# A change to a kernel

A Trainium2 kernel in Tile for eight cores. Each change is traced through the code before it is run; then its result is given, and at the end why.

## The inputs

From the reference program:

~~~python
D_MODEL = 1024
BATCH = 1
SEQ = 512
DEPTH = 2
GRID_W = 64
CTX_LEN = 256
HEAD_DIM = 64
NA_HEADS = 8
NA_WIDTH = NA_HEADS * HEAD_DIM
WIN_R = 8
WIN_C = 16
GQA_Q_HEADS = 8
GQA_KV_HEADS = 2
GQA_GROUP = GQA_Q_HEADS // GQA_KV_HEADS
GQA_WIDTH = GQA_Q_HEADS * HEAD_DIM
GQA_KV_WIDTH = GQA_KV_HEADS * HEAD_DIM
Q_BLOCK = 128
ROPE_THETA = 10000.0
ROT_AXIS = HEAD_DIM // 2
EPS = 1e-6
SPLIT_SIZES = (NA_WIDTH, NA_WIDTH, GQA_KV_WIDTH, GQA_KV_WIDTH,
               NA_WIDTH, GQA_WIDTH, NA_WIDTH, GQA_WIDTH, D_MODEL, D_MODEL)
KV_COLS = 2 * NA_WIDTH + 2 * GQA_KV_WIDTH
IN_COLS = sum(SPLIT_SIZES)
kernel_name = "hybrid_na_gqa_prefix_dit"
_drawn_inputs = setup_float32
def setup_float32(seed: int = 0) -> dict:
    key = jax.random.key(0)
    ks = jax.random.split(key, 16)
    f32 = jnp.float32
    nrm = lambda k, shape, s: jax.random.normal(k, shape, f32) * s
    return {
        "x": nrm(ks[0], (BATCH, SEQ, D_MODEL), 1.0),
        "c": nrm(ks[1], (BATCH, D_MODEL), 1.0),
        "ctx": nrm(ks[2], (BATCH, CTX_LEN, D_MODEL), 1.0),
        "c_ctx": nrm(ks[3], (D_MODEL,), 1.0),
        "w_ada": nrm(ks[4], (DEPTH, D_MODEL, 3 * D_MODEL), D_MODEL ** -0.5),
        "b_ada": nrm(ks[5], (DEPTH, 3 * D_MODEL), 0.02),
        "norm_g": 1.0 + nrm(ks[6], (DEPTH, D_MODEL), 0.05),
        "w_in": nrm(ks[7], (DEPTH, D_MODEL, IN_COLS), D_MODEL ** -0.5),
        "q_norm_a": 1.0 + nrm(ks[8], (DEPTH, HEAD_DIM), 0.05),
        "k_norm_a": 1.0 + nrm(ks[9], (DEPTH, HEAD_DIM), 0.05),
        "q_norm_b": 1.0 + nrm(ks[10], (DEPTH, HEAD_DIM), 0.05),
        "k_norm_b": 1.0 + nrm(ks[11], (DEPTH, HEAD_DIM), 0.05),
        "rpb": nrm(ks[12], (DEPTH, NA_HEADS, 2 * WIN_R - 1, 2 * WIN_C - 1), 0.1),
        "w_o_a": nrm(ks[13], (DEPTH, NA_WIDTH, D_MODEL), NA_WIDTH ** -0.5),
        "w_o_b": nrm(ks[14], (DEPTH, GQA_WIDTH, D_MODEL), GQA_WIDTH ** -0.5),
        "w_out": nrm(ks[15], (DEPTH, D_MODEL, D_MODEL), D_MODEL ** -0.5),
    }
def setup_float32(seed=0):
    import zlib
    import numpy as np
    out = dict(_drawn_inputs(seed))
    spreads = {}
    factors = {'b_ada': 3.645,
     'norm_g': 3.98,
     'q_norm_a': 8.0,
     'k_norm_a': 8.0,
     'q_norm_b': 8.0,
     'k_norm_b': 8.0,
     'rpb': 8.0}
    for name, (base, spread) in spreads.items():
        noise = np.random.default_rng([zlib.crc32(name.encode()), seed]).standard_normal(out[name].shape)
        drawn = base * np.exp(spread * noise) if base else spread * noise
        out[name] = __import__('jax').numpy.asarray(drawn.astype(out[name].dtype))
    for name, factor in factors.items():
        out[name] = (out[name] * factor).astype(out[name].dtype)
    return out
def setup_inputs():
    return {k: jnp.asarray(v).astype(jnp.bfloat16) for k, v in setup_float32(0).items()}
~~~

## The kernel

This version passes the check below.

~~~python
import numpy as np
import ml_dtypes
import concourse.tile as tile
import concourse.bass as bass
from concourse import mybir
AF = mybir.ActivationFunctionType
OP = mybir.AluOpType
AX = mybir.AxisListType
BF, F32, F32R, F16 = mybir.dt.bfloat16, mybir.dt.float32, mybir.dt.float32r, mybir.dt.float16
ALL = ("core_a", "core_b", "hbm")
G = [list(range(8))]
SL = [(0, 3), (1, 5), (3, 7), (5, 8)]
XL = [(0, 4), (0, 6), (2, 8), (4, 8)]
XO = [0, 4, 10, 16]
NEG = -1e30
LO, HI, FULL = slice(0, 64), slice(64, 128), slice(0, 128)
def input_shard_spec():
    return {
        "ctx": (None, ALL, None),
        "w_ada": (None, None, ALL),
        "b_ada": (None, ALL),
        "rpb": (None, ALL, None, None),
    }
def _tables():
    cst = np.zeros((128, 512), np.float32)
    cst[:, 0:128] = np.eye(128)
    cst[:, 128:256] = 1.0 / 1024
    cst[0:64, 256:320] = 1.0 / 64
    cst[64:128, 320:384] = 1.0 / 64
    cst[0:64, 384:448] = np.eye(64)
    for h in range(2):
        for a in range(2):
            for j in range(16):
                cst[64 + a * 32 + h * 16 + j, 384 + 64 + h * 32 + a * 16 + j] = 1.0
    cst = cst.astype(ml_dtypes.bfloat16)
    inv = 1.0 / (10000.0 ** (np.arange(16, dtype=np.float32) / 16))
    rope = np.ones((64, 2, 72), np.float32)
    for a, sl in enumerate((slice(0, 8), slice(8, 72))):
        ang = np.arange(sl.stop - sl.start, dtype=np.float32)[None] * inv[:, None].astype(np.float32)
        for h in range(2):
            s = slice(h * 32 + a * 16, h * 32 + a * 16 + 16)
            rope[s, 0, sl] = np.cos(ang)
            rope[s, 1, sl] = np.sin(ang) if h == 0 else -np.sin(ang)
    p = np.arange(128)
    kc0 = (p // 64) * 8 + p % 8
    mask = np.full((128, 20, 8), NEG, np.float32)
    for kt in range(4):
        for s in range(*XL[kt]):
            qc = s * 8 + np.arange(8)
            cs = np.clip(qc - 8, 0, 48)
            kc = 16 * kt + kc0
            ok = (kc[:, None] >= cs[None]) & (kc[:, None] < cs[None] + 16)
            mask[:, XO[kt] + s - XL[kt][0], :] = np.where(ok, 0.0, NEG)
    return cst, rope, mask.reshape(128, 160).astype(ml_dtypes.bfloat16)
def kernel(tc, ins, outs):
    nc = tc.nc
    v, sc, gp, pe = nc.vector, nc.scalar, nc.gpsimd, nc.tensor
    out = outs[0]
    x, c, ctx, c_ctx = ins["x"], ins["c"], ins["ctx"], ins["c_ctx"]
    w_ada, b_ada, norm_g, w_in = ins["w_ada"], ins["b_ada"], ins["norm_g"], ins["w_in"]
    pid = nc.partition_id()
    cst_np, rope_np, mask_np = _tables()
    cst_d = nc.inline_tensor(cst_np, name="cst_d")
    rope_d = nc.inline_tensor(rope_np, name="rope_d")
    mask_d = nc.inline_tensor(mask_np, name="mask_d")
    zero_d = nc.inline_tensor(np.zeros((2, 512), ml_dtypes.bfloat16), name="zero_d")
    rscr = nc.dram_tensor("rscr", (2, 512), BF, kind="Internal")
    escr = nc.dram_tensor("escr", (2, 16, 15, 32), BF, kind="Internal")
    with tc.sbuf_pool(name="sb", bufs=1) as sb, tc.psum_pool(name="ps", bufs=1) as psp, \
            tc.manual_schedule():
        sc.preload_act_table_set("natural_log_exp_and_others")
        PS = psp.tile([128, 4096], F32, name="PS")
        def B(i):
            return PS[:, 512 * i:512 * i + 512]
        def T(shape, dt, name):
            return sb.tile(shape, dt, name=name)
        cv2 = T([128, 2, 8], BF, "cv2")
        wada = T([128, 2, 8, 384], BF, "wada")
        wsrc = w_ada.rearrange("l (p k) c -> l p k c", p=128)
        cst = T([128, 512], BF, "cst")
        rows = T([32, 128], BF, "rows")
        rows2 = T([4, 128], BF, "rows2")
        xn = T([64, 1024], BF, "xn")
        cn = T([32, 1024], BF, "cn")
        nc.sync.dma_start(out=cv2[:, 0, :], in_=c[0, :].rearrange("(p k) -> p k", p=128))
        nc.scalar.dma_start(out=cv2[:, 1, :], in_=c_ctx[:].rearrange("(p k) -> p k", p=128))
        nc.sync.dma_start(out=wada[:, 0, 0:4], in_=wsrc[0, :, 0:4])
        nc.sync.dma_start(out=wada[:, 0, 4:8], in_=wsrc[0, :, 4:8])
        warm_ = T([128, 512], F16, "pt0")
        v.memset(warm_[:], 0.0)
        v.memset(rows[:], 0.0)
        nc.scalar.dma_start(out=cst[:], in_=cst_d[:, :])
        nc.scalar.dma_start(out=rows[16:22, :], in_=b_ada[:, :].flatten().rearrange("(r p) -> r p", p=128))
        nc.scalar.dma_start(out=rows[0:16, :], in_=norm_g[:, :].flatten().rearrange("(r p) -> r p", p=128))
        nc.sync.dma_start(out=xn[:], in_=x[0].rearrange("(r c) d -> r c d", c=64)[:, bass.ds(pid * 8, 8), :])
        WC = {n: T([128, 8, w], BF, "WC" + n) for n, w in (("k", 128), ("q", 128), ("v", 128), ("z", 128), ("g", 256))}
        WF = {n: T([128, 8, w], F32R, "WF" + n) for n, w in (("k", 128), ("q", 128), ("v", 128), ("z", 128), ("g", 256))}
        WO = T([128, 8, 1024], BF, "WO")
        WOUT = T([128, 8, 1024], BF, "WOUT")
        COLS = {"k": [(0, 1, 64), (1024, 4, 64)], "q": [(1280, 1, 64), (1792, 1, 64)],
                "v": [(512, 1, 64), (1152, 4, 64)], "z": [(2304, 1, 64), (2816, 1, 64)],
                "g": [(3328, 1, 128), (4352, 1, 128)]}
        def load_win(l, names):
            for nm in names:
                for i, (base, div, n) in enumerate(COLS[nm]):
                    off = (pid // div if div > 1 else pid) * n + base
                    nc.sync.dma_start(out=WC[nm][:, :, i * n:i * n + n],
                                      in_=w_in[l, :, bass.ds(off, n)].rearrange("(k p) c -> p k c", p=128))
        def conv(nm, e):
            if nm in "kq":
                e.tensor_copy(WF[nm][:, :, 0:64], WC[nm][:, :, 0:64])
                for h in range(2):
                    e.tensor_copy(WF[nm][:, :, 64 + 32 * h:96 + 32 * h].rearrange("p k (a j) -> p k a j", a=2),
                                  WC[nm][:, :, 64:128].rearrange("p k (a h j) -> p k h a j", a=2, h=2)[:, :, h])
            else:
                e.tensor_copy(WF[nm][:], WC[nm][:])
        def load_wo(l):
            for i in range(2):
                hs = slice(4 * i, 4 * i + 4)
                nc.sync.dma_start(out=WO[0:64, hs], in_=ins["w_o_a"][l].rearrange("(h p) c -> p h c", p=64)[:, hs])
                nc.sync.dma_start(out=WO[64:128, hs], in_=ins["w_o_b"][l].rearrange("(h p) c -> p h c", p=64)[:, hs])
        def load_wout(l):
            for i in range(4):
                hs = slice(2 * i, 2 * i + 2)
                nc.sync.dma_start(out=WOUT[:, hs], in_=ins["w_out"][l].rearrange("(k p) c -> p k c", p=128)[:, hs])
        nc.sync.dma_start(out=cn[:], in_=ctx[0])
        for r0, nm in ((0, "q_norm_"), (2, "k_norm_")):
            for i in range(2):
                nc.sync.dma_start(out=rows2[r0:r0 + 2, 64 * i:64 * i + 64], in_=ins[nm + "ab"[i]][:, :])
        load_win(0, "kq")
        mask = T([128, 20, 8], BF, "mask")
        TB = [T([128, 8, 32], BF, f"TB{l}") for l in range(2)]
        def load_tb(l):
            for g2 in range(2):
                nc.sync.dma_start(out=TB[l][g2 * 64:g2 * 64 + 64].rearrange("p a b -> p (a b)"),
                                  in_=bass.AP(escr, (l * 16 + g2 * 8) * 480, [[32, 8], [480, 8], [1, 256]]))
        cf = T([128, 128], F32R, "cf")
        eps = T([128, 1], F32, "eps")
        vec = T([128, 32], F32, "vec")
        qkv = T([128, 4], F32, "qkv")
        rope = T([128, 2, 72], F32, "rope")
        rg = T([128, 2, 2, 8], F32, "rg")
        XT = T([128, 8, 96], F32, "XT")
        XG = T([128, 8, 96], F32, "XG")
        c35 = T([128, 1], F32, "c35")
        QA, KA, QB, KB = (T([128, 768], F32R, n) for n in ("QA", "KA", "QB", "KB"))
        VA = T([128, 6, 128], F16, "VA")
        VB = T([128, 6, 128], F16, "VB")
        BIAS = T([128, 20, 8, 8], BF, "BIAS")
        MOD = [T([128, 8, 6], F32, f"MOD{l}") for l in range(2)]
        HF = [T([128, 8 * n, 8], F32R, f"HF{n}") for n in (64, 32)]
        AT = [T([128, 8, 96], F16, f"AT{l}") for l in range(2)]
        TG = [T([128, 8, 2, 96], F16, f"TG{l}") for l in range(2)]
        OUT_ = T([128, 8, 512], BF, "OUT")
        OUT = [OUT_[64 * i:64 * i + 64] for i in range(2)]
        hv = [HF[q][:].rearrange("p (R t) b -> p R t b", R=8) for q in range(2)]
        ident, on1024, bd64 = cst[:, 0:128], cst[:, 128:256], cf[:]
        zt = T([128, 768], F32, "zt")
        rt = T([128, 2, 2, 512], F32, "rt")
        sq = T([128, 8, 96], BF, "sq")
        rs = T([128, 96], F32, "rs")
        ht = zt[:].rearrange("p (b t) -> p b t", b=8)
        hf = [T([128, n, 8], F32R, f"hf{n}") for n in (64, 32)]
        sqk = [T([128, 512], F32R, f"sqk{i}") for i in range(2)]
        rq = [T([128, 512], F32, f"rq{i}") for i in range(2)]
        pt = [warm_] + [T([128, 512], F16, f"pt{i}") for i in range(1, 6)]
        mm_ = T([128, 4], F32, "mm_")
        ma, mb, mc = (T([128, 4], BF, n) for n in ("ma", "mb", "mc"))
        mbc = T([128, 4], BF, "mbc")
        vt = T([128, 768], F16, "vt")
        sz = T([128, 768], F32, "sz")
        lnd = T([128, 768], F32, "lnd")
        t2 = [lnd[:, 0:512], zt[:, 0:512]]
        att = T([128, 768], F16, "att")
        tg = [T([128, 8, 2, n], F16, f"tg{n}") for n in (64, 32)]
        sg = [T([128, 512], F32, f"sg{i}") for i in range(2)]
        t1 = [t[:] for t in sg]
        m1 = [T([128, 4, 96], F16, f"m1{i}") for i in range(2)]
        m2 = [T([128, 4, 96], F16, f"m2{i}") for i in range(2)]
        mg = T([128, 8, 96], F16, "mg")
        xf = T([128, 8, 64], BF, "xf")
        xo = sq[:].rearrange("p b t -> p (b t)")[:, 0:512]
        nc.gpsimd.dma_start(out=rscr[:, 8:473], in_=ins["rpb"][:, 0].rearrange("l a b -> l (a b)"))
        nc.gpsimd.dma_start(out=rscr[:, 0:8], in_=zero_d[:, 0:8])
        nc.gpsimd.dma_start(out=rscr[:, 473:512], in_=zero_d[:, 0:39])
        gp.memset(VA[:], 1.0)
        gp.memset(VB[:], 1.0)
        v.memset(sz[:], 0.0)
        v.memset(lnd[:], 1.0)
        for e, t, q in ((v, QA, HI), (v, QB, LO), (gp, KA, HI), (gp, KB, LO)):
            e.tensor_copy(t[q, :], sz[q, :])
        gp.memset(BIAS[:], NEG)
        cs_ = T([128, 2, 8], F32, "cs_")
        ce = T([128, 2, 8], F32, "ce")
        chl = T([128, 4, 8], F16, "chl")
        v.memset(eps[:], 1e-6)
        v.memset(c35[:], 35.0)
        v.tensor_scalar(cs_[:], cv2[:], -1.0, 80.0, op0=OP.mult, op1=OP.min)
        sc.activation(ce[:], cs_[:], AF.Exp)
        sc.activation(KA[64:65, :], lnd[64:65, :], AF.Copy)
        sc.activation(KB[0:1, :], lnd[0:1, :], AF.Copy)
        v.tensor_scalar(ce[:], ce[:], 1.0, None, op0=OP.add)
        v.reciprocal(ce[:], ce[:])
        v.tensor_tensor(out=cs_[:], in0=cv2[:], in1=ce[:], op=OP.mult)
        v.tensor_copy(chl[:, 0:2], cs_[:])
        v.tensor_tensor(out=chl[:, 2:4], in0=cs_[:], in1=chl[:, 0:2], op=OP.subtract)
        v.tensor_copy(cf[:], cst[:, 256:384])
        def warm(n, lhsT, rhs):
            w = B(3)
            for i in range(n):
                pe.matmul(w[:, 0:rhs.free_size()], lhsT=lhsT, rhs=rhs, start=True, stop=True)
        warm(11, warm_[:, 0:128], warm_[:])
        shared = [t[:] for t in MOD + HF + AT + TG + [OUT_]]
        with tc.collective(replica_groups=G, shared_outs=shared, sems=20) as cc:
            sems = iter(cc.sems)
            def bcast(dst, src, **kw):
                s = next(sems)
                inc = cc.remote_dma_broadcast_einops(dst, src, remote_sem=s, **kw)
                cc.wait_inc(s, inc, acquire=[dst])
            mods = {}
            def mod_part(l):
                mp = B(1)[:, 0:12].rearrange("p (b q) -> p b q", b=3)
                for b in range(3):
                    for k in range(8):
                        pe.matmul(mp[:, b], lhsT=wada[:, l, k, b * 128:b * 128 + 128], rhs=chl[:, :, k],
                                  start=(k == 0), stop=(k == 7))
                mm = T([128, 3, 4], F32, f"mm{l}")
                my = T([128, 3, 2], F32, f"my{l}")
                v.tensor_copy(mm[:], mp)
                v.tensor_tensor(out=my[:], in0=mm[:, :, 0:2], in1=mm[:, :, 2:4], op=OP.add)
                v.tensor_tensor(out=my[:], in0=my[:], in1=vec[:, 16 + 3 * l:19 + 3 * l].unsqueeze(2).to_broadcast([128, 3, 2]), op=OP.add)
                bcast(MOD[l][:], my[:].rearrange("p a b -> p (a b)"), repeat="R p f -> S p R f")
            def mod_use(l):
                md = MOD[l][:].rearrange("p r (b q) -> p (r b) q", q=2)
                gs = T([128, 8, 2], F32, f"gs{l}")
                v.scalar_tensor_tensor(gs[:], md[:, 8:16], 1.0, vec[:, 8 * l:8 * l + 8].unsqueeze(2).to_broadcast([128, 8, 2]), op0=OP.add, op1=OP.mult)
                gth = T([128, 8, 2], F32, f"gth{l}")
                v.tensor_scalar(gth[:], md[:, 16:24], 0.5, None, op0=OP.mult)
                mods[l] = (md[:, 0:8], gs, gth)
            vps = B(4)
            pe.matmul(vps[:, 0:32], lhsT=rows[:], rhs=ident[0:32, 0:32], start=True, stop=True)
            v.tensor_copy(vec[:], vps[:, 0:32])
            mod_part(0)
            for l in range(2):
                nc.sync.dma_start(out=escr[l], in_=bass.AP(rscr, l * 512, [[1, 16], [31, 15], [1, 32]]))
            load_win(0, "v")
            load_win(0, "z")
            nc.sync.dma_start(out=mask[:], in_=mask_d[:, :].rearrange("p (s c) -> p s c", c=8))
            load_tb(0)
            nc.sync.dma_start(out=rope[64:128], in_=rope_d[:, :, :])
            qb_ = T([128, 4], BF, "qb_")
            xps = PS[:, 2048:3072].rearrange("p (b t) -> p b t", b=8)
            for b in range(8):
                pe.matmul(xps[:, b, 0:64], lhsT=xn[:, b * 128:b * 128 + 128], rhs=ident[0:64, 0:64], start=True, stop=True)
            for b in range(8):
                pe.matmul(xps[:, b, 64:96], lhsT=cn[:, b * 128:b * 128 + 128], rhs=ident[0:32, 0:32], start=True, stop=True)
            for a, b in ((slice(0, 4), slice(4, 8)), (slice(4, 8), slice(0, 4))):
                sc.activation(sq[:, a], xps[:, a, 0:96], AF.Square)
                v.tensor_copy(XT[:, b], xps[:, b, 0:96])
            def make_qkv():
                pr = B(6)
                pe.matmul(pr[:, 0:4], lhsT=rows2[:], rhs=ident[0:4, 0:4], start=True, stop=True)
                v.tensor_copy(qb_[:], pr[:, 0:4])
                pr2 = B(7)
                pe.matmul(pr2[:, 0:4], lhsT=cst[:, 384:512], rhs=qb_[:], start=True, stop=True)
                v.tensor_scalar(qkv[:, 0:2], pr2[:, 0:2], 0.125, None, op0=OP.mult)
                v.tensor_copy(qkv[:, 2:4], pr2[:, 2:4])
            def scale_x(l, bs, q, e=v):
                s, n = (slice(64, 96), 32) if q else (slice(0, 64), 64)
                gs = mods[l][1]
                e.tensor_tensor(out=XG[:, bs, s], in0=XT[:, bs, s], in1=gs[:, bs, q:q + 1].to_broadcast([128, bs.stop - bs.start, n]), op=OP.mult)
            def norm_h(l):
                ms = B(1)
                for k in range(8):
                    pe.matmul(ms[:, 0:96], lhsT=on1024, rhs=sq[:, k], start=(k == 0), stop=(k == 7))
                sc.activation(rs[:], ms[:, 0:96], AF.Ln, bias=eps[:])
                sc.activation(rs[:], rs[:], AF.Exp, scale=-0.5)
                bc = lambda t, q, n: t[:, :, q:q + 1].to_broadcast([128, 8, n])
                if l == 0:
                    mod_use(0)
                    scale_x(0, slice(0, 8), 1)
                    scale_x(0, slice(0, 8), 0, gp)
                sh = mods[l][0]
                for q, t0, s in ((1, 0, slice(64, 96)), (0, 0, slice(0, 32)), (0, 32, slice(32, 64))):
                    d = hf[q][:, t0:t0 + 32].rearrange("p t b -> p b t")
                    v.tensor_tensor(out=ht[:, :, s], in0=XG[:, :, s], in1=rs[:, s].unsqueeze(1).to_broadcast([128, 8, 32]), op=OP.mult)
                    v.tensor_tensor(out=d, in0=ht[:, :, s], in1=bc(sh, q, 32), op=OP.add)
                bcast(hv[1].rearrange("p R t b -> p R (t b)"), hf[1][:].rearrange("p t b -> p (t b)"), repeat="R p f -> S p R f")
                for i in range(2):
                    ts = slice(32 * i, 32 * i + 32)
                    bcast(hv[0][:, :, ts].rearrange("p R t b -> p R (t b)"), hf[0][:, ts].rearrange("p t b -> p (t b)"), repeat="R p f -> S p R f")
                warm(20 if l else 14, on1024, sq[:].rearrange("p b t -> p (b t)")[:, 0:512])
            def bias_tables(l):
                for kt in range(4):
                    s0, s1 = SL[kt]
                    o = XO[kt] + s0 - XL[kt][0]
                    n = s1 - s0
                    hi = 32 - (s0 - (2 * kt - 1)) * 8
                    src = TB[l][:, ::-1, hi - 8 * n:hi][:, :, ::-1].rearrange("p r (s c) -> p s r c", c=8)
                    gp.tensor_tensor(out=BIAS[:, o:o + n], in0=src,
                                     in1=mask[:, o:o + n].unsqueeze(2).to_broadcast([128, n, 8, 8]), op=OP.add)
            for l in range(2):
                cq = l == 0
                xc = lambda t: t[:, 0:512].rearrange("p (R t) -> p R t", R=8)
                if l == 0:
                    conv("k", gp)
                    conv("q", gp)
                    norm_h(0)
                    conv("v", gp)
                    bias_tables(0)
                    conv("z", gp)
                    make_qkv()
                    sc.activation(WC["g"][0:1, 0, 0:1], HF[1][0:1, 0, 0:1].bitcast(F32), AF.Copy)
                    load_win(0, "g")
                    nc.sync.dma_start(out=wada[:, 1], in_=wsrc[1])
                    load_wo(0)
                    load_win(1, "kqvz")
                    load_wout(0)
                    load_tb(1)
                for j, gi in ((0, 2 + l), (1, l)):
                    v.tensor_scalar(rg[HI, j], rope[HI, :, 0:8], qkv[HI, gi:gi + 1], None, op0=OP.mult)
                    for a in range(2):
                        for i in range(2):
                            rr = rg[HI, j, a, 4 * i:4 * i + 4].unsqueeze(1).unsqueeze(3).to_broadcast([64, 8, 4, 8])
                            cc_ = rope[HI, a, 8:72].rearrange("p (s c) -> p s c", s=8).unsqueeze(2).to_broadcast([64, 8, 4, 8])
                            v.tensor_tensor(out=rt[HI, a, j, 256 * i:256 * i + 256].rearrange("p (s r c) -> p s r c", s=8, r=4),
                                            in0=rr, in1=cc_, op=OP.mult)
                def px(dst, nm, rhs, off=0):
                    for k in range(8):
                        pe.matmul(dst, lhsT=WF[nm][:, k, off:off + 128], rhs=rhs(k), start=(k == 0), stop=(k == 7))
                rc = lambda k: HF[1][:, :, k]
                rx = lambda i: (lambda k: hv[0][:, :, 32 * i:32 * i + 32, k])
                rfull = lambda k: HF[0][:, :, k]
                xi = lambda t, i: t.rearrange("p (R t) -> p R t", R=8)
                def kq(ps, rhs, q):
                    px(ps[:, 0:256], "k", rhs)
                    if q:
                        px(ps[:, 256:512], "q", rhs)
                def sumsq(n, i):
                    pe.matmul(B(5)[:, 0:n], lhsT=bd64, rhs=sqk[i % 2][:, 0:n], start=True, stop=True)
                    sc.activation(rq[i % 2][:, 0:n], B(5)[:, 0:n], AF.Ln, bias=eps[:])
                    sc.activation(rq[i % 2][:, 0:n], rq[i % 2][:, 0:n], AF.Exp, scale=-0.5)
                def square(ps, n, i):
                    sc.activation(sqk[i % 2][:, 0:n], ps[:, 0:n], AF.Square)
                KQ = ((KA, KB, 2 + l, slice(0, 256)), (QA, QB, l, slice(256, 512)))
                def scale(dst, ps, r, cols, gi, part):
                    v.scalar_tensor_tensor(dst, ps[part, cols], qkv[part, gi:gi + 1], r[part, cols], op0=OP.mult, op1=OP.mult)
                r8 = lambda t: t.rearrange("p (R t) -> p R t", R=8)
                def scale3(dst, ps, r, cols, gi, part):
                    v.scalar_tensor_tensor(dst, r8(ps[part, cols]), qkv[part, gi:gi + 1], r8(r[part, cols]), op0=OP.mult, op1=OP.mult)
                def chunk(t, i, part):
                    return t[part, 0:512].rearrange("p (R h t) -> p R h t", R=8, h=2)[:, :, i, :]
                def rope_b(i, ps, raw=None):
                    o2 = lambda t: t.rearrange("p (a t) -> p a t", a=2)
                    a, b = slice(64, 96), slice(96, 128)
                    tb = lambda f, s: rt[s, f, :, 256 * i:256 * i + 256]
                    v.tensor_tensor(out=o2(t1[i][HI]), in0=o2(ps[HI]), in1=tb(0, HI), op=OP.mult)
                    e, ps = (v, ps) if raw is None else (gp, raw)
                    e.tensor_tensor(out=o2(t2[i][a]), in0=o2(ps[b]), in1=tb(1, b), op=OP.mult)
                    e.tensor_tensor(out=o2(t2[i][b]), in0=o2(ps[a]), in1=tb(1, a), op=OP.mult)
                    gp.tensor_tensor(out=t1[i][HI], in0=t1[i][HI], in1=t2[i][HI], op=OP.add)
                def rope_s(i, r):
                    for TA, TB_, gi, cols in KQ:
                        gp.tensor_tensor(out=chunk(TB_, i, HI), in0=r8(t1[i][HI, cols]), in1=r8(r[HI, cols]), op=OP.mult)
                def pieces(nm, out_, rhs, off, ks):
                    for k in ks:
                        pe.matmul(out_, lhsT=WF[nm][:, k, off:off + 128], rhs=rhs(k), start=(k == 0), stop=(k == 7))
                def sig_a(ps, e):
                    sc.activation(e, ps, AF.Relu, bias=c35[:])
                def sig_b(e):
                    sc.activation(e, e, AF.Exp, scale=-1.0, bias=c35[:])
                    sc.activation(e, e, AF.Ln, bias=1.0)
                def sig_c(dst, e):
                    sc.activation(dst, e, AF.Exp, scale=-1.0)
                def mrow(b, row, cm, e=None):
                    mr = B(b)
                    for t, m in enumerate(cm):
                        pe.matmul(mr[0:1, t * 128:t * 128 + 128], lhsT=m, rhs=ident, start=True, stop=True)
                def max_a(qt, b):
                    ps = B(b)
                    ks = range(max(0, 2 * qt - 1), min(8, 2 * qt + 3))
                    n = len(ks) * 64
                    q = QA[0:64, qt * 128:qt * 128 + 128]
                    k0 = min(ks[0], 4)
                    w0 = 0 if qt else 256
                    win = lambda a, b: ps[:, w0 + (a - k0) * 64:w0 + (b - k0) * 64]
                    pe.matmul(ps[:, 256 - w0:512 - w0], lhsT=q, rhs=KA[0:64, 512:768], start=True, stop=True)
                    pe.matmul(win(k0, k0 + 4), lhsT=q, rhs=KA[0:64, k0 * 64:k0 * 64 + 256], start=True, stop=False)
                    for kt in range(max(0, qt - 1), min(4, qt + 2)):
                        a, b = max(2 * kt, ks[0]), min(2 * kt + 2, ks[-1] + 1)
                        o = XO[kt] + 2 * qt - XL[kt][0]
                        pe.matmul(win(a, b), lhsT=BIAS[:, o:o + 2].rearrange("p a b c -> p (a b c)"),
                                  rhs=ident[:, a * 64 - kt * 128:b * 64 - kt * 128], start=False, stop=(b > ks[-1]))
                    r0 = (ks[0] - k0) * 64
                    v.reduce_max(ma[:, qt:qt + 1], ps[:, r0:r0 + 256 + n], axis=AX.X)
                def max_b(t, b, pc_):
                    q = QB[64:128, t * 128:t * 128 + 128]
                    pe.matmul(pc_, lhsT=q, rhs=KB[64:128, 512:768], start=True, stop=True)
                    pe.matmul(B(b), lhsT=q, rhs=KB[64:128, 0:512], start=True, stop=True)
                    v.reduce_max(mb[:, t:t + 1], B(b), axis=AX.X)
                def max_bc(t, ps):
                    v.reduce_max(mbc[:, t:t + 2], ps.rearrange("p (t k) -> p t k", t=2), axis=AX.X)
                def max_c(i, TQ, TK, part, b):
                    for t in range(2):
                        pe.matmul(B(b)[:, 256 * t:256 * t + 256], lhsT=TQ[part, 512 + t * 128:640 + t * 128], rhs=TK[part, 512:768], start=True, stop=True)
                def max_cr(i, b):
                    v.reduce_max(mc[:, 2 * i:2 * i + 2], B(b).rearrange("p (t k) -> p t k", t=2), axis=AX.X)
                def probs(i, b, TQ, TK, kt, q0, q1, bias):
                    n = q1 - q0
                    qs = q0 if n >= 256 else min(q0, 256)
                    st = B(b)[:, q0 - qs:q0 - qs + n]
                    pe.matmul(B(b)[:, 0:max(n, 256)], lhsT=TK[:, kt * 128:kt * 128 + 128], rhs=TQ[:, qs:qs + max(n, 256)], start=True, stop=(bias is None))
                    if bias is not None:
                        pe.matmul(st, lhsT=ident, rhs=bias, start=False, stop=True)
                    sc.activation(pt[i][:, 0:n], st, AF.Exp)
                KTS = (4, 5, 0, 1, 2, 3)
                def pa(i, b):
                    kt = KTS[i]
                    if kt < 4:
                        s0, s1 = SL[kt]
                        o = XO[kt] + s0 - XL[kt][0]
                        probs(i, b, QA, KA, kt, s0 * 64, s1 * 64, BIAS[:, o:o + s1 - s0].rearrange("p a b c -> p (a b c)"))
                    else:
                        probs(i, b, QA, KA, kt, 0, 512, None)
                def pva(i):
                    kt = KTS[i]
                    s0, s1 = SL[kt] if kt < 4 else (0, 8)
                    pe.matmul(oa[:, s0 * 64:s1 * 64], lhsT=VA[:, kt], rhs=pt[i][:, 0:(s1 - s0) * 64], start=(i == 0), stop=(i == 5))
                def pb(i, b):
                    probs(i, b, QB, KB, KTS[i], 0, 512, None)
                def pvb(i):
                    pe.matmul(ob[:, 0:512], lhsT=VB[:, KTS[i]], rhs=pt[i][:], start=(i == 0), stop=(i == 5))
                def inv(o_, num, den, cols):
                    sc.activation(lnd[num, cols], o_[den], AF.Ln)
                    sc.activation(lnd[num, cols], lnd[num, cols], AF.Exp, scale=-1.0)
                def gate(o_, num, cols):
                    v.tensor_tensor(out=sz[num, cols], in0=sz[num, cols], in1=o_[num], op=OP.mult)
                def post(num, cols):
                    v.tensor_tensor(out=att[num, cols], in0=lnd[num, cols], in1=sz[num, cols], op=OP.mult)
                nz = 768 if cq else 512
                X, XC = slice(0, 512), slice(512, 768)
                pc, p0, p1 = B(4), B(6), B(7)
                nc_ = 512 if cq else 256
                vt_, zw = PS[:, 0:768], PS[:, 1024:1792]
                kq(pc, rc, cq)
                square(pc, nc_, 0)
                pieces("v", vt_[:, XC], rc, 0, range(0, 6))
                sumsq(nc_, 0)
                pieces("v", vt_[:, XC], rc, 0, range(6, 8))
                kq(p0, rx(0), True)
                square(p0, 512, 1)
                raw = XG[:].rearrange("p b t -> p (b t)")[:, 0:512]
                sc.activation(raw[HI], p0[HI], AF.Copy)
                for TA, TB_, gi, cols in KQ[:2 if cq else 1]:
                    scale(TA[LO, XC], pc, rq[0], cols, gi, LO)
                    scale(TB_[HI, XC], pc, rq[0], cols, gi, HI)
                if cq:
                    pieces("z", zw[:, XC], rc, 0, range(0, 5))
                sumsq(512, 1)
                rope_b(0, p0, raw)
                kq(p1, rx(1), True)
                square(p1, 512, 0)
                for TA, TB_, gi, cols in KQ:
                    scale3(chunk(TA, 0, LO), p0, rq[1], cols, gi, LO)
                rope_s(0, rq[1])
                if cq:
                    pieces("z", zw[:, XC], rc, 0, range(5, 8))
                pieces("z", zw[:, X], rfull, 0, range(0, 2 if cq else 3))
                sumsq(512, 0)
                rope_b(1, p1)
                pieces("z", zw[:, X], rfull, 0, range(2 if cq else 3, 8))
                for TA, TB_, gi, cols in KQ:
                    scale3(chunk(TA, 1, LO), p1, rq[0], cols, gi, LO)
                rope_s(1, rq[0])
                zr = XG[:].rearrange("p b t -> p (b t)")
                sig_a(zw[:, 0:nz], zr[:, 0:nz])
                sc.activation(sz[:, 0:nz], zr[:, 0:nz], AF.Exp, scale=-1.0, bias=c35[:])
                sc.activation(sz[:, 0:nz], sz[:, 0:nz], AF.Ln, bias=1.0)
                sc.activation(sz[:, 0:nz], sz[:, 0:nz], AF.Exp, scale=-1.0)
                if l == 0:
                    conv("g", gp)
                    load_win(1, "g")
                gp.tensor_scalar(zr[:, 0:nz], zr[:, 0:nz], -35.0, None, op0=OP.add)
                gp.tensor_tensor(out=sz[:, 0:nz], in0=sz[:, 0:nz], in1=zr[:, 0:nz], op=OP.mult)
                pieces("v", vt_[:, X], rfull, 0, range(0, 3))
                for t in range(4):
                    max_a(t, 4 + t)
                max_b(0, 4, B(2)[:, 0:256])
                pieces("v", vt_[:, X], rfull, 0, range(3, 5))
                max_b(1, 5, B(2)[:, 256:512])
                max_bc(0, B(2))
                pieces("v", vt_[:, X], rfull, 0, range(5, 7))
                mrow(7, None, [ma[:, t:t + 1] for t in range(4)])
                sc.activation(QA[64:65, X], B(7)[0:1, :], AF.Copy, scale=-1.0)
                max_b(2, 4, B(2)[:, 0:256])
                pieces("v", vt_[:, X], rfull, 0, range(7, 8))
                sc.activation(vt[:], vt_, AF.Copy)
                pa(0, 5)
                max_b(3, 6, B(2)[:, 256:512])
                max_bc(2, B(2))
                v.tensor_tensor(out=mb[:], in0=mb[:], in1=mbc[:], op=OP.max)
                pa(1, 7)
                vp = vt_.rearrange("p (t c) -> p t c", t=6)
                for t in range(6):
                    pe.matmul(vp[:, t], lhsT=vt[:, t * 128:t * 128 + 128], rhs=ident, start=True, stop=True)
                sc.activation(VA[:, :, 0:64], vp[:, :, 0:64], AF.Copy)
                sc.activation(VB[:, :, 64:128], vp[:, :, 64:128], AF.Copy)
                oa, ob, oc = B(0), B(2), B(1)
                pieces("g", B(3), rfull, 0, range(0, 2))
                pa(2, 4)
                pva(0)
                pa(3, 5)
                pva(1)
                mrow(6, None, [mb[:, t:t + 1] for t in range(4)])
                v.tensor_scalar(QB[0:1, X], B(6)[0:1, :], -1.0, None, op0=OP.mult)
                pa(4, 7)
                pva(2)
                pa(5, 4)
                pva(3)
                if cq:
                    max_c(0, QA, KA, LO, 5)
                    max_cr(0, 5)
                    max_c(1, QB, KB, HI, 7)
                    max_cr(1, 7)
                pva(4)
                pva(5)
                v.reciprocal(lnd[LO, X], oa[HI])
                pb(0, 6)
                pb(1, 4)
                pb(2, 5)
                if cq:
                    mrow(1, None, [mc[:, t:t + 1] for t in range(4)])
                    sc.activation(QA[64:65, XC], B(1)[0:1, 0:256], AF.Copy, scale=-1.0)
                pieces("g", B(3), rfull, 0, range(2, 4))
                pvb(0)
                pb(3, 7)
                if cq:
                    sc.activation(QB[0:1, XC], B(1)[0:1, 256:512], AF.Copy, scale=-1.0)
                pvb(1)
                pb(4, 6)
                pvb(2)
                pb(5, 4)
                pvb(3)
                if cq:
                    ptc = [T([128, 512], F16, f"ptc{i}") for i in range(2)]
                    for i, b in ((0, 5), (1, 7)):
                        for j, (TQ, TK) in enumerate(((QA, KA), (QB, KB))):
                            pe.matmul(B(b)[:, 256 * j:256 * j + 256], lhsT=TK[:, 512 + i * 128:640 + i * 128], rhs=TQ[:, XC], start=True, stop=True)
                pvb(4)
                pvb(5)
                gate(oa, LO, X)
                post(LO, X)
                sc.activation(lnd[HI, X], ob[LO], AF.Ln)
                gate(ob, HI, X)
                sc.activation(lnd[HI, X], lnd[HI, X], AF.Exp, scale=-1.0)
                post(HI, X)
                bcast(AT[l][:, :, 0:64], att[:, X].rearrange("p (s f) -> p s f", s=8), rearrange="R p S f -> S p R f")
                pieces("g", B(3), rfull, 0, range(4, 8))
                if cq:
                    for i, b in ((0, 5), (1, 7)):
                        sc.activation(ptc[i][:], B(b), AF.Exp)
                    for j, V_ in enumerate((VA, VB)):
                        for i in range(2):
                            pe.matmul(oc[:, 256 * j:256 * j + 256], lhsT=V_[:, 4 + i], rhs=ptc[i][:, 256 * j:256 * j + 256], start=(i == 0), stop=(i == 1))
                    inv(oc[:, 0:256], LO, HI, XC)
                    inv(oc[:, 256:512], HI, LO, XC)
                    gate(oc[:, 0:256], LO, XC)
                    gate(oc[:, 256:512], HI, XC)
                    post(LO, XC)
                    post(HI, XC)
                    bcast(AT[l][:, :, 64:96], att[:, XC].rearrange("p (s f) -> p s f", s=8), rearrange="R p S f -> S p R f")
                v3 = lambda t: t.rearrange("p (s f) -> p s f", s=8)
                sc.activation(tg[0][:, :, 0, :], v3(B(3)), AF.Tanh, scale=0.5)
                px(B(4), "g", rfull, 128)
                sc.activation(tg[0][:, :, 1, :], v3(B(4)), AF.Tanh, scale=0.5)
                bcast(TG[l][:, :, :, 0:64], tg[0][:], rearrange="R p S j f -> S p R j f")
                if cq:
                    for j in range(2):
                        px(B(6)[:, 256 * j:256 * j + 256], "g", rc, 128 * j)
                    sc.activation(tg[1][:].rearrange("p s j f -> p j s f"), B(6).rearrange("p (j s f) -> p j s f", j=2, s=8), AF.Tanh, scale=0.5)
                    bcast(TG[l][:, :, :, 64:96], tg[1][:], rearrange="R p S j f -> S p R j f")
                sc.preload_act_table_set("natural_log_exp_and_others")
                if l == 0:
                    mod_part(1)
                    for nm in "kqvz":
                        conv(nm, gp)
                    bias_tables(1)
                    conv("g", gp)
                n = 96 if cq else 64
                oo = [[B(b).rearrange("p (b t) -> p b t", b=4) for b in bs] for bs in ((5, 7), (4, 6))]
                for b in range(8):
                    for h in range(8):
                        for i, r in ((0, LO), (1, HI)):
                            pe.matmul(oo[b // 4][i][:, b % 4, 0:n], lhsT=WO[r, h, b * 128:b * 128 + 128], rhs=AT[l][r, h, 0:n], start=(h == 0), stop=(h == 7))
                    if b % 4 == 3:
                        i = b // 4
                        bs = slice(4 * i, 4 * i + 4)
                        v.scalar_tensor_tensor(m1[i][:, :, 0:n], TG[l][:, bs, 0, 0:n], 1.0, oo[i][0][:, :, 0:n], op0=OP.add, op1=OP.mult)
                        v.scalar_tensor_tensor(m2[i][:, :, 0:n], TG[l][:, bs, 1, 0:n], 1.0, oo[i][1][:, :, 0:n], op0=OP.add, op1=OP.mult)
                        v.tensor_tensor(out=mg[:, bs, 0:n], in0=m1[i][:, :, 0:n], in1=m2[i][:, :, 0:n], op=OP.add)
                gt = mods[l][2]
                if l == 0:
                    mod_use(1)
                for b in range(8):
                    ot = B((0, 1, 2, 3, 5, 7, 4, 6)[b])[:, 0:n]
                    for k in range(8):
                        pe.matmul(ot, lhsT=WOUT[:, k, b * 128:b * 128 + 128], rhs=mg[:, k, 0:n], start=(k == 0), stop=(k == 7))
                    for q, s in ((0, slice(0, 64)), (1, slice(64, 96)))[:2 if cq else 1]:
                        v.scalar_tensor_tensor(XT[:, b, s], ot[:, s], gt[:, b, q:q + 1], XT[:, b, s], op0=OP.mult, op1=OP.add)
                    if l == 0:
                        sc.activation(sq[:, b], XT[:, b], AF.Square)
                        if b % 4 == 3:
                            for q in range(2):
                                scale_x(1, slice(b - 3, b + 1), q)
                    else:
                        sc.activation(xf[:, b], XT[:, b, 0:64], AF.Copy)
                        if b % 4 == 3:
                            i = b // 4
                            fp = B(i)
                            for j in range(4):
                                pe.matmul(fp[64 * i:64 * i + 64, j * 128:j * 128 + 128], lhsT=xf[:, 4 * i + j], rhs=ident, start=True, stop=True)
                            v.tensor_copy(xo[64 * i:64 * i + 64], fp[64 * i:64 * i + 64, :])
                            bcast(OUT[i], xo[64 * i:64 * i + 64], repeat="R p f -> S p R f")
                if l == 0:
                    norm_h(1)
                    gp.tensor_copy(WO[0:1, 0, 0:1], HF[0][0:1, 511, 0:1].bitcast(F32))
                    load_wo(1)
                    load_wout(1)
        for i in range(2):
            ov = out[0, :, 512 * i:512 * i + 512].rearrange("(r s c) d -> r c s d", r=8, s=8)
            for r in range(8):
                (nc.sync if r % 2 else nc.scalar).dma_start(out=ov[r], in_=OUT[i][r * 8:r * 8 + 8])
~~~

## The check

Each version is built for the chip and then run in the instruction-level simulator with its race detector on. The run must end, and the outputs must be finite and agree with the reference within bounds. A version can fail by a data race, a semaphore race, a deadlock, NaN or inf, wrong values, a read of memory that it has not written, or a refusal by the build. The simulator fills memory that was never written with NaN and refuses most reads of bytes that still belong to an earlier tile. Tile gives a tile its slot at its first write; tiles of one tag take their slots in the order in which the code first writes them, while other ready work may be reordered; a deadlock over slots is found when the kernel is built.

## Change 1, to the kernel above

~~~diff
--- before.py
+++ after.py
@@ -51,7 +51,11 @@
             kc = 16 * kt + kc0
             ok = (kc[:, None] >= cs[None]) & (kc[:, None] < cs[None] + 16)
             mask[:, XO[kt] + s - XL[kt][0], :] = np.where(ok, 0.0, NEG)
-    return cst, rope, mask.reshape(128, 160).astype(ml_dtypes.bfloat16)
+    late = np.zeros((128, 704), ml_dtypes.bfloat16)
+    late[:, 0:256] = cst[:, 256:512]
+    late[:, 256:416] = mask.reshape(128, 160).astype(ml_dtypes.bfloat16)
+    late[64:128, 416:704] = rope.reshape(64, 144).view(ml_dtypes.bfloat16)
+    return np.ascontiguousarray(cst[:, 0:256]), late.view(np.float32)
 def kernel(tc, ins, outs):
     nc = tc.nc
     v, sc, gp, pe = nc.vector, nc.scalar, nc.gpsimd, nc.tensor
@@ -59,12 +63,11 @@
     x, c, ctx, c_ctx = ins["x"], ins["c"], ins["ctx"], ins["c_ctx"]
     w_ada, b_ada, norm_g, w_in = ins["w_ada"], ins["b_ada"], ins["norm_g"], ins["w_in"]
     pid = nc.partition_id()
-    cst_np, rope_np, mask_np = _tables()
+    cst_np, late_np = _tables()
     cst_d = nc.inline_tensor(cst_np, name="cst_d")
-    rope_d = nc.inline_tensor(rope_np, name="rope_d")
-    mask_d = nc.inline_tensor(mask_np, name="mask_d")
-    zero_d = nc.inline_tensor(np.zeros((2, 512), ml_dtypes.bfloat16), name="zero_d")
-    rscr = nc.dram_tensor("rscr", (2, 512), BF, kind="Internal")
+    late_d = nc.inline_tensor(late_np, name="late_d")
+    zero_d = nc.inline_tensor(np.zeros((3, 47), ml_dtypes.bfloat16), name="zero_d")
+    rscr = nc.dram_tensor("rscr", (1, 3 * 512), BF, kind="Internal")
     escr = nc.dram_tensor("escr", (2, 16, 15, 32), BF, kind="Internal")
     with tc.sbuf_pool(name="sb", bufs=1) as sb, tc.psum_pool(name="ps", bufs=1) as psp, \
             tc.manual_schedule():
@@ -77,7 +80,9 @@
         cv2 = T([128, 2, 8], BF, "cv2")
         wada = T([128, 2, 8, 384], BF, "wada")
         wsrc = w_ada.rearrange("l (p k) c -> l p k c", p=128)
-        cst = T([128, 512], BF, "cst")
+        cst = T([128, 256], BF, "cst")
+        latef = T([128, 352], F32, "late")
+        late = latef[:].bitcast(BF)
         rows = T([32, 128], BF, "rows")
         rows2 = T([4, 128], BF, "rows2")
         xn = T([64, 1024], BF, "xn")
@@ -87,11 +92,16 @@
         nc.sync.dma_start(out=wada[:, 0, 0:4], in_=wsrc[0, :, 0:4])
         nc.sync.dma_start(out=wada[:, 0, 4:8], in_=wsrc[0, :, 4:8])
         warm_ = T([128, 512], F16, "pt0")
+        v.memset(rows[:], 0.0)
         v.memset(warm_[:], 0.0)
-        v.memset(rows[:], 0.0)
+        gp.dma_start(out=rows[16:22, :], in_=b_ada[:, :].flatten().rearrange("(r p) -> r p", p=128))
+        gp.dma_start(out=rows[0:16, :], in_=norm_g[:, :].flatten().rearrange("(r p) -> r p", p=128))
+        gp.dma_start(out=bass.AP(rscr, 0, [[512, 3], [1, 47]]), in_=zero_d[:, :])
+        gp.dma_start(out=bass.AP(rscr, 47, [[512, 2], [1, 465]]), in_=ins["rpb"][:, 0].rearrange("l a b -> l (a b)"))
+        for r0, nm in ((0, "q_norm_"), (2, "k_norm_")):
+            for i in range(2):
+                gp.dma_start(out=rows2[r0:r0 + 2, 64 * i:64 * i + 64], in_=ins[nm + "ab"[i]][:, :])
         nc.scalar.dma_start(out=cst[:], in_=cst_d[:, :])
-        nc.scalar.dma_start(out=rows[16:22, :], in_=b_ada[:, :].flatten().rearrange("(r p) -> r p", p=128))
-        nc.scalar.dma_start(out=rows[0:16, :], in_=norm_g[:, :].flatten().rearrange("(r p) -> r p", p=128))
         nc.sync.dma_start(out=xn[:], in_=x[0].rearrange("(r c) d -> r c d", c=64)[:, bass.ds(pid * 8, 8), :])
         WC = {n: T([128, 8, w], BF, "WC" + n) for n, w in (("k", 128), ("q", 128), ("v", 128), ("z", 128), ("g", 256))}
         WF = {n: T([128, 8, w], F32R, "WF" + n) for n, w in (("k", 128), ("q", 128), ("v", 128), ("z", 128), ("g", 256))}
@@ -124,12 +134,11 @@
                 hs = slice(2 * i, 2 * i + 2)
                 nc.sync.dma_start(out=WOUT[:, hs], in_=ins["w_out"][l].rearrange("(k p) c -> p k c", p=128)[:, hs])
         nc.sync.dma_start(out=cn[:], in_=ctx[0])
-        for r0, nm in ((0, "q_norm_"), (2, "k_norm_")):
-            for i in range(2):
-                nc.sync.dma_start(out=rows2[r0:r0 + 2, 64 * i:64 * i + 64], in_=ins[nm + "ab"[i]][:, :])
         load_win(0, "kq")
-        mask = T([128, 20, 8], BF, "mask")
+        mask = late[:, 256:416].rearrange("p (s c) -> p s c", c=8)
         TB = [T([128, 8, 32], BF, f"TB{l}") for l in range(2)]
+        def load_escr(l):
+            nc.sync.dma_start(out=escr[l], in_=bass.AP(rscr, 39 + 512 * l, [[1, 16], [31, 15], [1, 32]]))
         def load_tb(l):
             for g2 in range(2):
                 nc.sync.dma_start(out=TB[l][g2 * 64:g2 * 64 + 64].rearrange("p a b -> p (a b)"),
@@ -138,7 +147,7 @@
         eps = T([128, 1], F32, "eps")
         vec = T([128, 32], F32, "vec")
         qkv = T([128, 4], F32, "qkv")
-        rope = T([128, 2, 72], F32, "rope")
+        rope = latef[:, 208:352].rearrange("p (f n) -> p f n", f=2)
         rg = T([128, 2, 2, 8], F32, "rg")
         XT = T([128, 8, 96], F32, "XT")
         XG = T([128, 8, 96], F32, "XG")
@@ -180,11 +189,6 @@
         mg = T([128, 8, 96], F16, "mg")
         xf = T([128, 8, 64], BF, "xf")
         xo = sq[:].rearrange("p b t -> p (b t)")[:, 0:512]
-        nc.gpsimd.dma_start(out=rscr[:, 8:473], in_=ins["rpb"][:, 0].rearrange("l a b -> l (a b)"))
-        nc.gpsimd.dma_start(out=rscr[:, 0:8], in_=zero_d[:, 0:8])
-        nc.gpsimd.dma_start(out=rscr[:, 473:512], in_=zero_d[:, 0:39])
-        gp.memset(VA[:], 1.0)
-        gp.memset(VB[:], 1.0)
         v.memset(sz[:], 0.0)
         v.memset(lnd[:], 1.0)
         for e, t, q in ((v, QA, HI), (v, QB, LO), (gp, KA, HI), (gp, KB, LO)):
@@ -204,11 +208,12 @@
         v.tensor_tensor(out=cs_[:], in0=cv2[:], in1=ce[:], op=OP.mult)
         v.tensor_copy(chl[:, 0:2], cs_[:])
         v.tensor_tensor(out=chl[:, 2:4], in0=cs_[:], in1=chl[:, 0:2], op=OP.subtract)
-        v.tensor_copy(cf[:], cst[:, 256:384])
         def warm(n, lhsT, rhs):
             w = B(3)
             for i in range(n):
                 pe.matmul(w[:, 0:rhs.free_size()], lhsT=lhsT, rhs=rhs, start=True, stop=True)
+        v.memset(VA[:], 1.0)
+        v.memset(VB[:], 1.0)
         warm(11, warm_[:, 0:128], warm_[:])
         shared = [t[:] for t in MOD + HF + AT + TG + [OUT_]]
         with tc.collective(replica_groups=G, shared_outs=shared, sems=20) as cc:
@@ -241,13 +246,10 @@
             pe.matmul(vps[:, 0:32], lhsT=rows[:], rhs=ident[0:32, 0:32], start=True, stop=True)
             v.tensor_copy(vec[:], vps[:, 0:32])
             mod_part(0)
-            for l in range(2):
-                nc.sync.dma_start(out=escr[l], in_=bass.AP(rscr, l * 512, [[1, 16], [31, 15], [1, 32]]))
-            load_win(0, "v")
-            load_win(0, "z")
-            nc.sync.dma_start(out=mask[:], in_=mask_d[:, :].rearrange("p (s c) -> p s c", c=8))
+            load_win(0, "vz")
+            load_escr(0)
+            nc.sync.dma_start(out=latef[:], in_=late_d[:, :])
             load_tb(0)
-            nc.sync.dma_start(out=rope[64:128], in_=rope_d[:, :, :])
             qb_ = T([128, 4], BF, "qb_")
             xps = PS[:, 2048:3072].rearrange("p (b t) -> p b t", b=8)
             for b in range(8):
@@ -258,11 +260,12 @@
                 sc.activation(sq[:, a], xps[:, a, 0:96], AF.Square)
                 v.tensor_copy(XT[:, b], xps[:, b, 0:96])
             def make_qkv():
+                v.tensor_copy(cf[:], late[:, 0:128])
                 pr = B(6)
                 pe.matmul(pr[:, 0:4], lhsT=rows2[:], rhs=ident[0:4, 0:4], start=True, stop=True)
                 v.tensor_copy(qb_[:], pr[:, 0:4])
                 pr2 = B(7)
-                pe.matmul(pr2[:, 0:4], lhsT=cst[:, 384:512], rhs=qb_[:], start=True, stop=True)
+                pe.matmul(pr2[:, 0:4], lhsT=late[:, 128:256], rhs=qb_[:], start=True, stop=True)
                 v.tensor_scalar(qkv[:, 0:2], pr2[:, 0:2], 0.125, None, op0=OP.mult)
                 v.tensor_copy(qkv[:, 2:4], pr2[:, 2:4])
             def scale_x(l, bs, q, e=v):
@@ -307,8 +310,8 @@
                     conv("q", gp)
                     norm_h(0)
                     conv("v", gp)
+                    conv("z", gp)
                     bias_tables(0)
-                    conv("z", gp)
                     make_qkv()
                     sc.activation(WC["g"][0:1, 0, 0:1], HF[1][0:1, 0, 0:1].bitcast(F32), AF.Copy)
                     load_win(0, "g")
@@ -316,6 +319,7 @@
                     load_wo(0)
                     load_win(1, "kqvz")
                     load_wout(0)
+                    load_escr(1)
                     load_tb(1)
                 for j, gi in ((0, 2 + l), (1, l)):
                     v.tensor_scalar(rg[HI, j], rope[HI, :, 0:8], qkv[HI, gi:gi + 1], None, op0=OP.mult)
~~~

### Trace

1. The diff, in order.
 - `_tables`: packs the upper half of `cst`, `mask` and `rope` into `late`, (128, 704) bf16, returned as (128, 352) float32. `cst` shrinks to 256 columns.
 - `kernel` head: `late_d` replaces `rope_d` and `mask_d`; `zero_d` becomes (3, 47); `rscr` becomes (1, 1536).
 - Tiles: `cst` [128, 256]; new `latef`, with `late` its bf16 view. `mask` and `rope` become views of it.
 - Early loads: `rows`, `rscr` and `rows2` DMAs go to the gpsimd queue near the top; the `rows` memset comes before that of `warm_`.
 - `load_escr(l)`: layer 0 before `load_tb(0)`, layer 1 before `load_tb(1)`.
 - `VA`/`VB` memsets go from gpsimd to vector; the `cf` copy moves into `make_qkv`.
 - `load_win(0, "vz")`; `conv("z", gp)` goes ahead of `bias_tables(0)`.

2. Host packing. `late[:, 0:256] = cst[:, 256:512]` runs after `cst` was cast to bfloat16, so the dtypes match. The mask takes 160 columns, 256 to 415. `rope.reshape(64, 144).view(bfloat16)` gives 288 columns, and 416 + 288 = 704. Viewing as float32 halves 704 to 352. Column 416 in bf16 is column 208 in float32, and `latef[:, 208:352]` is 144 = 2 × 72, laid out by `"p (f n) -> p f n"` with f=2 as before. Rope rows sit in partitions 64 to 127, where every reader uses `HI`. Could a pair of bf16 values form a float32 NaN? The top half fixes the exponent, and each stored bf16 (0, 1, 1/64, -1e30) is finite, so no. The DMA has no cast: float32 on both sides.

3. Index moves. Old `cst[:, 256:384]` (the 1/64 blocks) is now `late[:, 0:128]`, which `cf` copies. Old `cst[:, 384:512]` is `late[:, 128:256]`, used as `lhsT` with bf16 `qb_`. Both match. What remains of `cst` is read through `ident` (0:128) and `on1024` (128:256), both inside 256 columns. No other `cst` slice remains.

4. SBUF bytes per partition. Removed: 512 from `cst`, 320 from `mask`, 576 from `rope`, that is 1408. Added: 352 × 4 = 1408. All are multiples of 32 bytes, so the total does not change.

5. `rscr` contents. The zero write `[[512, 3], [1, 47]]` covers 0–46, 512–558, 1024–1070. The rpb write, offset 47, `[[512, 2], [1, 465]]`, covers 47–511 and 559–1023. The two are disjoint, and 0–1070 is complete. `load_escr(0)` reads from 39; its largest index is 39 + 15 + 14·31 + 31 = 519. `load_escr(1)` reads 551 to 1031. Neither reaches 1071.
 Values: formerly rpb sat 8 past the read base; now 47 − 39 = 8, and 559 − 551 = 8. After layer 0's last value at 511 the read meets zeros at 512–519; formerly index 473–480 also held zeros. For layer 1 the tail 1024–1031 is zero. The tables in `escr` are the same.

6. Who orders the `rscr` reads? The writes are on the gpsimd queue and the read on sync. The Trainium skill's DMA page says that DMAs are ordered only by a completion semaphore. Tile traces accesses and emits these waits; no raw semaphore was removed with the block. The writes now use hand-built APs of the same tensor handle that the read names, so overlap is found on one tensor. The interleaved spans may at worst cost an extra wait between zero and rpb writes. Nothing here leaves a pair unordered.

7. `escr`. One layer is 16·15·32 = 7680 elements. `load_tb(0)` with g2=0 ends at 7·32 + 7·480 + 255 = 3839, and with g2=1 it ends at 7679. So layer 0's readers never touch layer 1, which is written later. `load_tb(1)` starts at 7680 and is emitted straight after `load_escr(1)`, which writes that whole layer first.

8. Early gpsimd DMAs. `v.memset(rows[:], 0.0)` is emitted before the two `rows` DMAs, so they wait for it and land after it; rows 16–21 and 0–15 are disjoint. Rows 22–31 stay zero, hence finite in the `vps` matmul. The four `rows2` DMAs fill all 4 partitions and 128 columns before `make_qkv` reads them. They are plain bf16 copies, legal on this queue, and none touches PSUM. Does gpsimd block on something later? Its first wait is on the vector engine's first memset, which waits on nothing.

9. `late` writers and readers. The sole write is `nc.sync.dma_start(out=latef[:], in_=late_d[:, :])`, covering all 128 partitions. Readers are `bias_tables` (gpsimd), `make_qkv` (vector, then tensor) and the rope tables at each layer's head. All are emitted after that DMA, since `norm_h(0)` and the loop come later. The views are made before the first write, but they hold only an access pattern of the tile; no read happens then. The bitcast changes element width from 4 to 2 bytes: the last dimension is dense and starts at 0, so 352 becomes 704. The only earlier bitcast kept the width; no printed line forbids this one, though the builder's handling of it is not printed. That is a small remaining risk.

10. Operand legality. `mask` is bf16 at byte 512, 2-byte aligned. `rope` starts at byte 832, 4-byte aligned. `late[:, 128:256]` as `lhsT` is 128 × 128 bf16. The `cf` copy goes bf16 to F32R in SBUF, as it did. `rg`'s reads use rope and `qkv` both on partition 64, same quadrant.

11. `cf` moved. Its reader is `bd64` in `sumsq`, first called in layer 0's attention part, after `make_qkv`. The `warm` calls use `warm_` and `on1024`, not `bd64`. The write therefore precedes the read.

12. `VA`/`VB` memset on vector. Both are float16 SBUF tiles, 768 columns. They are emitted before `warm(11, ...)`; the first other write is the scalar copy into `VA[:, :, 0:64]`, much later, leaving columns 64:128 at 1.0 for the denominator. Tile orders that cross-engine write. The gpsimd copies to `KA`/`KB` keep their places.

13. Queue cycles. Sync now runs the v and z loads, `load_escr(0)` (waiting on early gpsimd DMAs), `latef`, `load_tb(0)`. None waits on a later instruction. On gpsimd, `conv("z")` waits on the z loads, already ahead of `load_escr(0)`; then `bias_tables(0)` waits on `latef` and `TB0`. Later, `load_win(1, "kqvz")` waits on layer 0's convs, all emitted earlier. For its data, `load_escr(1)` waits only on long-finished `rscr` writes. The vector queue waits in `make_qkv` for `latef`, whose DMA depends on no vector work beyond the first memsets. No cycle appears.

14. Collective. `shared`, `sems=20` and every `bcast` call are untouched, so remote increments and waits keep their counts.

15. Weighing. No fault was found. The riskiest new access is the mixed-width read of `late`, closed by the full write `out=latef[:]` ahead of every reader and by 416/2 = 208; next is the sliding `rscr` read, closed by indices 519 and 1031 falling in zeroed ranges. The forecast is that the version passes, the width-changing bitcast being the main residual doubt.

Verdict before the run: it passes the check (chance of passing: 90 in 100).

### Result

The version passed the check.

## Why change 1 passed

A near version produced NaN or inf:

~~~text
concourse.bass_interp.WorkerFailure: Worker process crashed during simulation: 1 (exit code 1), 2 (exit code 1), 3 (exit code 1), 4 (exit code 1), 5 (exit code 1), 6 (exit code 1), 7 (exit code 1), 8 (exit code 1)
Worker 1 raised bass_rust.NonfiniteError: late_d has 164 nan elements, 0.18199573863636362%
(The other workers' errors are in this exception's `raised`, and on stderr.)
~~~

From that version to this one:

~~~diff
--- before.py
+++ after.py
@@ -56,5 +56,5 @@
     late[:, 256:416] = mask.reshape(128, 160).astype(ml_dtypes.bfloat16)
     late[64:128, 416:704] = rope.reshape(64, 144).view(ml_dtypes.bfloat16)
-    return np.ascontiguousarray(cst[:, 0:256]), late
+    return np.ascontiguousarray(cst[:, 0:256]), late.view(np.float32)
 def kernel(tc, ins, outs):
     nc = tc.nc
@@ -82,5 +82,6 @@
         wsrc = w_ada.rearrange("l (p k) c -> l p k c", p=128)
         cst = T([128, 256], BF, "cst")
-        late = T([128, 704], BF, "late")
+        latef = T([128, 352], F32, "late")
+        late = latef[:].bitcast(BF)
         rows = T([32, 128], BF, "rows")
         rows2 = T([4, 128], BF, "rows2")
@@ -147,5 +148,5 @@
         vec = T([128, 32], F32, "vec")
         qkv = T([128, 4], F32, "qkv")
-        rope = late[:, 416:704].bitcast(F32).rearrange("p (f n) -> p f n", f=2)
+        rope = latef[:, 208:352].rearrange("p (f n) -> p f n", f=2)
         rg = T([128, 2, 2, 8], F32, "rg")
         XT = T([128, 8, 96], F32, "XT")
@@ -248,5 +249,5 @@
             load_win(0, "vz")
             load_escr(0)
-            nc.sync.dma_start(out=late[:], in_=late_d[:, :])
+            nc.sync.dma_start(out=latef[:], in_=late_d[:, :])
             load_tb(0)
             qb_ = T([128, 4], BF, "qb_")
~~~

The easiest place to break was the packed constant. `late` mixes bf16 tables with `rope`, whose float32 words are stored through `.view(ml_dtypes.bfloat16)`. The upper half of such a word has the float32 exponent. The lower half holds arbitrary mantissa bits, and read as bf16 some of those halves have an all-ones exponent with a nonzero fraction, which is NaN.

The line that keeps it right is `return np.ascontiguousarray(cst[:, 0:256]), late.view(np.float32)`, with `latef = T([128, 352], F32, "late")` and the DMA `out=latef[:], in_=late_d[:, :]` of the same dtype. As float32, each rope word is finite again. Each pair of bf16 constants is finite too, because the upper half sets the exponent and every one of those constants is finite.

The near version returned `late` as bf16. Its message, `late_d has 164 nan elements, 0.18199573863636362%`, matches: 164 of 128 × 704 = 90112 elements is that percentage. The tensor named is the DRAM constant. The test judges an operand that it checks in the dtype of the view through which an instruction or a DMA reads it; the DMA reads `late_d[:, :]` with no bitcast, so there that dtype is the declared one, bf16. The bytes are the same in both versions. Views then give each reader its own type: `late = latef[:].bitcast(BF)` for constants and mask, `latef[:, 208:352]` for `rope`.

On a chip. No chip run of this version is shown, and a pass in the simulator leaves that open.

The trace in hindsight. Step 2 decided it: it asked whether paired bf16 values could form a float32 NaN and closed that by the exponent half. It did not ask the reverse, float32 halves read as bf16, which is the near version's fault. Step 11 stands: the `warm` calls use `warm_` and `on1024`, and `cf` is read only as `bd64` in `sumsq`, after `make_qkv`. Step 9 counts one earlier bitcast; the code has two, `HF[1][0:1, 0, 0:1].bitcast(F32)` and `HF[0][0:1, 511, 0:1].bitcast(F32)`, and both keep the width. Recounts hold: 519, 1031, 1070, 7680 and 1408 bytes each way. The pass settles the doubt of step 9 about a width-changing bitcast. Steps 6 and 8 rest on Tile's automatic waits, which the run did not contradict.

To carry over. When float32 and bf16 tables are packed into one constant, check that every element read is finite in the dtype of the view through which each DMA or instruction reads it, which is the declared dtype where the read takes no bitcast: float32 words split into bf16 halves can be NaN, while finite bf16 pairs make finite float32 words.
